# A change to a kernel

A Trainium2 kernel in raw Bass. Each change is traced through the code before it is run; then its result is given, and at the end why.

## The inputs

From the reference program:

~~~python
D_MODEL = 1024
BATCH = 1
SEQ = 256
DEPTH = 1
GRID_W = 64
CTX_LEN = 256
N_MIXERS = 2
N_CONV_LAYERS = (DEPTH + N_MIXERS - 1) // N_MIXERS
N_DELTA_LAYERS = DEPTH // N_MIXERS
CONV_WIDTH = 31
DN_HEADS = 8
DN_HEAD_DIM = D_MODEL // DN_HEADS
DN_SHORT_CONV = 5
DN_CHUNK = 64
N_DIRS = 2
DN_QKV = 3 * D_MODEL
DN_IN = 4 * D_MODEL + 2 * N_DIRS * DN_HEADS
FFN_HIDDEN = 4 * D_MODEL
EPS = 1e-6
DEPTH_2 = 2
BLOCK_Q = 128
MLA_HEADS = 6
MLA_Q_LORA = 384
MLA_KV_LORA = 256
MLA_NOPE = 64
MLA_ROPE = 32
MLA_V = 64
ROPE_THETA = 10000.0
DSA_HEADS = 5
DSA_DIM = 64
IDX_HEADS = 8
IDX_DIM = 64
DSA_TOPK = 256
SB_HEADS = 5
SB_DIM = 64
REL_BUCKETS = 32
REL_MAX_DIST = 128
D_FF = -(-8 * D_MODEL // (3 * 256)) * 256
PLE_DIM = 256
MIX_WIDTH = MLA_HEADS * MLA_V + DSA_HEADS * DSA_DIM + SB_HEADS * SB_DIM
D_IN = sum(IN_SPLITS)
_drawn_inputs = setup_inputs
def setup_inputs(seed=0):
    out = dict(first_inputs(seed))
    for name, value in second_inputs(seed + 1).items():
        if name != "x":
            out[name + "_2"] = value
    return out
def setup_inputs(seed=0):
    import zlib
    import numpy as np
    out = dict(_drawn_inputs(seed))
    spreads = {}
    factors = {'norm1_g': 5.307,
     'norm2_g': 3.363,
     'conv_b_pw1': 5.529,
     'conv_b_dw': 3.539,
     'conv_ln_g': 4.745,
     'conv_ln_b': 5.328,
     'conv_b_pw2': 4.036,
     'mla_q_norm_2': 7.229,
     'mla_kv_norm_2': 3.897,
     'ple_norm_2': 4.545}
    for name, (base, spread) in spreads.items():
        noise = np.random.default_rng([zlib.crc32(name.encode()), seed]).standard_normal(out[name].shape)
        drawn = base * np.exp(spread * noise) if base else spread * noise
        out[name] = __import__('jax').numpy.asarray(drawn.astype(out[name].dtype))
    for name, factor in factors.items():
        out[name] = (out[name] * factor).astype(out[name].dtype)
    return out
~~~

## The kernel

This version passes the check below. Parts that the changes do not touch are left out, as marked.

~~~python
from contextlib import ExitStack
import numpy as np
import concourse.bass as bass
from concourse import mybir
F32 = mybir.dt.float32
F32R = mybir.dt.float32r
BF16 = mybir.dt.bfloat16
ALU = mybir.AluOpType
ACT = mybir.ActivationFunctionType
AX = mybir.AxisListType
P = 128
D = 1024
KT = D // P
SEQ = 256
NB = SEQ // P
EPS = 1e-6
LAYERS = 2
SEG = 64
SEGS = SEQ // SEG
TAPS = 31
HALO = TAPS // 2
PADDED = SEG + 2 * HALO
FFN1 = 4 * D
MLP_CHUNK = 512
MLP_CHUNKS = FFN1 // MLP_CHUNK
HM, NOPE, ROPE, VD = 6, 64, 32, 64
HALF = ROPE // 2
QK = NOPE + ROPE
QL, KVL = 384, 256
HD = 5
HI = 8
HS = 5
DH = 64
TOPK = 64
BUCKETS, MAX_DIST = 32, 128
DFF = 2816
FF_CHUNK = 256
FF_CHUNKS = DFF // FF_CHUNK
PLE = 256
SLOT = 2048
RAW_SLOTS = 4
SPLIT_SLOTS = 3
LOOKAHEAD = SPLIT_SLOTS - 1
NEG = -1.0e30
TAKEN = -3.0e38
IDX_COLS = HI * DH + DH + HI
MLA_COLS = QL + KVL + ROPE
DSA_COLS = (HD + 2) * DH
SV = HS * DH
SB_COLS = 2 * (HS - 1) * DH
SV_COLS = SV + 2 * DH
UQ_COLS = HM * QK
UKV_COLS = HM * (NOPE + VD)
ORDER5 = [0, 2, 1, 3, 4]
ORDER8 = [0, 2, 1, 3, 4, 6, 5, 7]
ORDER8_B0 = [0, 2, 4, 6, 1, 3, 5, 7]
def plan_units():
    units = []
    def add(stage, n, kts, cols, split=True):
        k0 = 0
        for i, k in enumerate(kts):
            units.append(dict(stage=stage, n=n, part=i, k0=k0, kts=k, cols=cols, split=split))
            k0 += k
    for v in range(2):
        for q in range(4):
            add(("mod", v), q, [KT], 256, split=False)
    for f in range(KT):
        add("pw1", f, [KT], 256)
    for v in range(2, 6):
        for q in range(4 if v < 5 else 0):
            add(("mod", v), q, [KT], 256, split=False)
    add("pw2", 0, [2] * 4, D)
    for q in range(4):
        add(("mod", 5), q, [KT], 256, split=False)
    for j in range(MLP_CHUNKS + 1):
        if j < MLP_CHUNKS:
            add("w1", j, [4, 4], MLP_CHUNK)
        if j:
            add("w2", j - 1, [2, 2], D)
    for layer in range(LAYERS):
        add(("mla", layer), 0, [3, 3, 2], MLA_COLS)
        add(("idx", layer), 0, [3, 3, 2], IDX_COLS)
        add(("dsa", layer), 0, [4, 4], DSA_COLS)
        add(("uq", layer), 0, [QL // P], UQ_COLS)
        add(("ukv", layer), 0, [KVL // P], UKV_COLS)
        add(("sb", layer), 0, [4, 4], SB_COLS)
        add(("sv", layer), 0, [4, 4], SV_COLS)
        add(("wo", layer), 0, [2] * 4, D)
        for j in range(FF_CHUNKS + 1):
            if j < FF_CHUNKS:
                add(("gu", layer), j, [4, 4], 2 * FF_CHUNK)
            if j:
                add(("dn", layer), j - 1, [2], D)
        add(("proj", layer), 0, [PLE // P], D)
        add(("gate", layer), 0, [2] * 4, D)
    at, split, landed = 0, 0, [0] * RAW_SLOTS
    for i, u in enumerate(units):
        u["index"] = i
        u["offset"] = at
        at += P * u["kts"] * u["cols"]
        u["slot"] = i % RAW_SLOTS
        landed[u["slot"]] += 16
        u["landed"] = landed[u["slot"]]
        if u["split"]:
            u["s"] = split
            split += 1
    return units, at
UNITS, STREAM = plan_units()
SPLIT = [u for u in UNITS if u["split"]]
def units_of(stage, n=0):
    return [u for u in UNITS if u["stage"] == stage and u["n"] == n]
def last_of(stage, n=0):
    return units_of(stage, n)[-1]
C_ID, C_TRI, C_OPEN, C_CAUSAL, C_STRICT = (i * P for i in range(5))
C_COS = C_STRICT + P
C_SIN = C_COS + NB * HALF
C_HOT = C_SIN + NB * HALF
HOT = 3 * P
C_END = C_HOT + HOT
POOL_TILES = (0, 1, 2)
DVE_GROUPS = ((3, 4), (5, 6))
PE_TILE = 7
ROWS = ("b_mod1", "b_mod0", "b_mod2", "b_mod3", "b_mod4", "b_mod5", "norm1_g", "b_pw2")
PRODUCTS = 2
GATES = 4
DIAGONALS = 16
LOW_ROW = 32
V_C, V_BPW1, V_BDW, V_LNG, V_LNB, V_DW = 0, 8, 24, 32, 40, 48
V_END = V_DW + KT * TAPS
def build(nc, stream, x, p_t, vectors, rows, rel, consts, out):
    ctx = ExitStack()
    with ctx:
        def sb(name, shape, dt=F32):
            return ctx.enter_context(nc.sbuf_tensor(name, shape, dt))
        def sem(name):
            return ctx.enter_context(nc.semaphore(name))
# ... lines 137 to 172 left out
        ps = ctx.enter_context(nc.psum_tensor("ps", [P, 8, 512], F32))
        def carve(table, start=0):
            views, at = {}, start
            for name, size in table:
                views[name] = scratch[:, at:at + size]
                at += size
            assert at <= 16512, at
            return views
        one = carve([("upad", KT * SEGS * PADDED), ("sig", GATES * SEQ), ("cv", KT * SEQ), ("rs", SEQ), ("sq", KT * SEQ), ("csb", KT * P), ("shift", D),
                     ("g1", D), ("g2", D), ("vec", V_END), ("ones", P), ("rbb", HD * P)])
        upad = one["upad"].rearrange("p (f s t) -> p f s t", f=KT, s=SEGS)
        sig = one["sig"].rearrange("p (b t) -> p b t", b=GATES)
        cv = one["cv"].rearrange("p (f t) -> p f t", f=KT)
        sq = one["sq"].rearrange("p (f t) -> p f t", f=KT)
        csb = one["csb"].rearrange("p (k m) -> p k m", k=KT)
        vec = one["vec"]
        rows_raw = one["cv"][0:LOW_ROW + len(ROWS), KT * SEQ - D:]
        brows = gh[0:LOW_ROW + len(ROWS)].rearrange("p k m -> p (k m)")[:, 0:D]
        pick = gl[0:LOW_ROW + len(ROWS)].rearrange("p k m -> p (k m)")[:, 0:len(ROWS) * P].rearrange("p (i m) -> p i m", i=len(ROWS))
        dw = vec[:, V_DW:V_END].rearrange("p (f k) -> p f k", f=KT)
        hid1 = one["sq"][:, 0:NB * MLP_CHUNK].rearrange("p (b c) -> p b c", b=NB)
        taps = one["sq"][:, 0:PRODUCTS * len(POOL_TILES) * SEQ].rearrange("p (i f t) -> p i f t", i=PRODUCTS, f=len(POOL_TILES))
        diagonals = xs[:].rearrange("p b (i m) -> p (b i) m", m=P)
        rbb = one["rbb"][0:BUCKETS + 1, :].rearrange("p (h m) -> p h m", h=HD)
        rb = one["cv"][0:BUCKETS + 1, 0:HD]
        hot = one["cv"][0:BUCKETS + 1, 512:512 + HOT]
        toep = one["sq"][:, 0:HD * 3 * P].rearrange("p (h d) -> p h d", h=HD)
        two = carve([("Z", 3072), ("X", 2304), ("Y", 2304), ("iqT", 4 * SEQ), ("ikT", SEQ), ("work", 3 * P),
                     ("dT", 3 * SEQ), ("dkT", SEQ), ("dv", NB * DH), ("sT", 6 * SEQ), ("sv", NB * SV),
# ... lines 202 to 218 left out
        work = [two["work"][:, 0:P], two["work"][:, P:3 * P]]
        dT = two["dT"].rearrange("p (t q) -> p t q", t=3)
        dkT = two["dkT"]
        dv = two["dv"].rearrange("p (b d) -> p b d", b=NB)
        sT = two["sT"].rearrange("p (t q) -> p t q", t=6)
        sv = two["sv"].rearrange("p (b c) -> p b c", b=NB)
        mv = two["mv"].rearrange("p (b h d) -> p b h d", b=NB, h=HM)
        qT = two["qT"].rearrange("p (h q) -> p h q", h=HM)
        kT = two["kT"].rearrange("p (h q) -> p h q", h=HM)
        three = carve([("pp", NB * D), ("sg", NB * D), ("hid", NB * FF_CHUNK), ("silu", NB * FF_CHUNK), ("pT", 2 * SEQ)])
        pp = three["pp"].rearrange("p (b c) -> p b c", b=NB)
        sg = three["sg"].rearrange("p (b c) -> p b c", b=NB)
        hid2 = three["hid"].rearrange("p (b c) -> p b c", b=NB)
        silu2 = three["silu"].rearrange("p (b c) -> p b c", b=NB)
        pT = three["pT"].rearrange("p (t q) -> p t q", t=2)
        skew = nc.dram_tensor("skew", (HD, P * 3 * P), F32, kind="Internal").ap()
        landed = [sem(f"landed{i}") for i in range(RAW_SLOTS)]
        names = """used hi_done lo_done in_consts in_vec in_x in_rows in_rel in_gain in_lora in_p in_skew out_skew
        masks_done init_p silu_c csb_done relb_ps toep_done relb_done mod_evac gain_row gain_ps mod_mid scaled
        pick_done sumsq var_done rstd_done h_ready xs_mid xs_ready xT_ps xh_ready xl_ready sig_done glu_done
        tap_ready tap_added diag_ready diag_used conv_first tile_done tile_biased conv_step mean_ps cent_done
        sq_done var_ps deviation ln_scale ln_done silu_done yh_done yl_done pw2_ps res_step w1_ps relu_done
        hid_done hidT_ps gh_done gl_done mlp_ps iqT_done ikd_done iw_done ikT_ps ikT_done isc_ps relu_i isc_step
        topk_step sel_done lora_sq lora_var lora_rstd cn_done kr_done cnT_ps dsa_evac q7_done kv_done sb_evac
        sv_evac rope_t rope_done kf_done qkT_ps qT_done kT_done m_sc m_max m_nm m_exp m_inv m_pT_ps m_pT m_o
        mix_m s_z s_abs c4_evac s_e s_ln s_sp s_zs s_w s_o mix_s d_sc d_b d_s d_nm d_exp d_inv d_pT_ps d_pT d_o
        mix_d wo_ps gu_ps silu_g hid_g dn_ps ph_done pl_done proj_ps proj_evac0 proj_evac1 gate_ps sig_g gmul
        outs""".split()
        S = {n: sem(n) for n in names}
        block = ctx.enter_context(nc.Block())
        def product(eng, stage, n=0):
            eng.wait_ge(S["used"], last_of(stage, n)["index"] + 1)
        def block_product(eng, first, value, b, stage, n=0):
            if b == 0:
                eng.wait_ge(S[first], value)
            else:
                product(eng, stage, n)
        EMBED_AT = 4
        SB_GROUPS = ((slice(0, 3), slice(5, 8)), (slice(3, 5), slice(0, 2)))
        MOD_BANK = [0, 2, 0, 2, 4, 6]
        NORMS = 3 + 3 * LAYERS + 1
        LAST = NORMS - 1
        def nval(n, b):
            return 2 * n + b + 1
        def deferred(n):
            return 3 < n < LAST and n % 3 != 0
        def hval(n, b):
            return 2 * (n - 1) + b + 1
        def xsval(n, b):
            return 2 * (n if n < 2 else n - 1) + b + 1
        def tval(t, b):
            return 2 * t + b + 1
        def norm_of(t):
            return t if t < 2 else 3 + 3 * ((t - 2) // 4) + (0, None, 1, 2)[(t - 2) % 4]
        def before_T(t):
            if t == 0:
                return None
            if t == 1:
                return last_of("pw2")
            layer, k = (t - 2) // 4, (t - 2) % 4
            if k == 0:
                return last_of("w1", MLP_CHUNKS - 1) if layer == 0 else last_of(("gate", layer - 1))
            return (None, last_of(("sv", layer)), last_of(("wo", layer)), last_of(("gu", layer), FF_CHUNKS - 1))[k]
        GAIN_ROWS = ["norm1_g", "norm2_g", "final_g"] + [f"{k}{l}" for l in range(LAYERS) for k in ("attn", "ffn", "ple")] + ["final"]
        @block.sync
        def _(sp):
            def weights(units):
                for u in units:
                    if u["index"] >= RAW_SLOTS:
                        old = UNITS[u["index"] - RAW_SLOTS]
                        if old["split"]:
                            sp.wait_ge(S["lo_done"], old["s"] + 1)
                        else:
                            sp.wait_ge(S["used"], old["index"] + 1)
                    n = u["kts"] * u["cols"]
                    src = stream[u["offset"]:u["offset"] + P * n].rearrange("(p n) -> p n", p=P)
                    sp.dma_start(raw[:, u["slot"], 0:n], src).then_inc(landed[u["slot"]], 16)
            def row(dst, name, s):
                sp.dma_start(dst, rows[name].partition_broadcast(P)).then_inc(S[s], 16)
            def gain_row(n):
                if n >= 2:
                    sp.wait_ge(S["xs_ready"] if n - 2 != 2 else S["h_ready"],
                               xsval(n - 2, 1) if n - 2 != 2 else hval(3, 1))
                row(gain[:, n % 2, :], GAIN_ROWS[n], "in_gain")
            def lora_row(layer):
                if layer:
                    sp.wait_ge(S["cn_done"], 4 * layer)
                row(lora_gain[:], f"lora{layer}", "in_lora")
# ... lines 307 to 323 left out
            first += 6
            at = units_of(("mod", 2), 0)[0]["index"]
            weights(UNITS[first:at])
            gain_row(1)
# ... lines 328 to 353 left out
        def _(act):
            fed = [0]
            def feed(unit, ahead=LOOKAHEAD):
                while fed[0] < min(unit["s"] + 1 + ahead, len(SPLIT)):
                    u = SPLIT[fed[0]]
                    act.wait_ge(landed[u["slot"]], u["landed"])
                    if u["s"] >= SPLIT_SLOTS:
                        act.wait_ge(S["used"], SPLIT[u["s"] - SPLIT_SLOTS]["index"] + 1)
                    n = u["kts"] * u["cols"]
                    nc.scalar.activation(hi[:, u["s"] % SPLIT_SLOTS, 0:n], raw[:, u["slot"], 0:n],
                                         ACT.Copy).then_inc(S["hi_done"], 1)
                    fed[0] += 1
            def squares(n):
                for b in range(NB):
                    if n:
                        act.wait_ge(S["h_ready"], hval(n, b))
                    else:
                        act.wait_ge(S["in_x"], 16)
                        act.wait_ge(S["init_p"], 2)
                    k = 2 * (n % 2) + b
                    dump = sg if deferred(n) else xs
                    nc.scalar.activation(dump[:, b, :], h[:, b, :], ACT.Square,
                                         accum_out=ss[:, k:k + 1]).then_inc(S["sumsq"], 1)
            def high_T(t):
                if before_T(t):
                    act.wait_ge(S["used"], before_T(t)["index"] + 1)
                for b in range(NB):
                    bank = 4 + 2 * b
                    act.wait_ge(S["xT_ps"], tval(t, b))
                    nc.scalar.activation(xh[:, :, b * P:(b + 1) * P],
                                         ps[:, bank:bank + 2, :].rearrange("p a (k m) -> p (a k) m", k=4),
                                         ACT.Copy).then_inc(S["xh_ready"], 1)
# ... lines 386 to 396 left out
            def tap_products(k):
                made = k - 1
                if k and made >= PRODUCTS:
                    act.wait_ge(S["tap_added"], made - PRODUCTS + 1)
                for i, f in enumerate(POOL_TILES):
                    src = upad[:, f, :, k:k + SEG]
                    dst = taps[:, made % PRODUCTS, i, :] if k else cv[:, f, :]
                    bias_ = vec[:, V_BDW + f:V_BDW + f + 1] if k == 0 else 0.0
                    ins = nc.scalar.activation(dst.rearrange("p (s t) -> p s t", s=SEGS), src, ACT.Identity,
                                               scale=dw[:, f, k:k + 1], bias=bias_)
                    ins.then_inc(S["tap_ready"] if k else S["conv_first"], 1)
            def diagonal(k):
                if k == 0:
                    act.wait_ge(S["xT_ps"], 2)
                if k >= DIAGONALS:
                    act.wait_ge(S["diag_used"], k - DIAGONALS + 1)
                nc.scalar.activation(diagonals[:, k % DIAGONALS, :], ident, ACT.Copy,
                                     scale=dw[:, PE_TILE, k:k + 1]).then_inc(S["diag_ready"], 1)
            def mod_copy(dst, v):
                product(act, ("mod", v), 3)
                nc.scalar.activation(dst, ps[:, MOD_BANK[v]:MOD_BANK[v] + 2, :].rearrange("p a c -> p (a c)"),
                                     ACT.Copy).then_inc(S["mod_evac"], 1)
            done = 0
            for f in range(KT):
                feed(units_of("pw1", f)[0], min(LOOKAHEAD, KT - 1 - f))
# ... lines 422 to 424 left out
                nc.scalar.activation(sig[:, f % GATES, :], ps[:, 4 + f % 4, SEQ:2 * SEQ], ACT.Sigmoid,
                                     bias=vec[:, V_BPW1 + KT + f:V_BPW1 + KT + f + 1]).then_inc(S["sig_done"], 1)
                if f >= POOL_TILES[-1]:
                    if f == POOL_TILES[-1]:
                        act.wait_ge(S["glu_done"], POOL_TILES[-1] + 1)
                        act.wait_ge(S["out_skew"], 16)
                    for k in range(done, done + 2):
                        tap_products(k)
                    done += 2
            made = 0
            for k in range(done, TAPS):
                tap_products(k)
                goal = min(TAPS, -(-TAPS * (k + 1 - done) // (TAPS - done)))
                for i in range(made, goal):
                    diagonal(i)
                made = goal
                if k == (done + TAPS) // 2:
                    mod_copy(one["g1"], 2)
            mod_copy(one["shift"], 3)
            act.wait_ge(S["tile_done"], 1)
            nc.scalar.activation(cv[:, PE_TILE, :], ps[:, 5, 0:SEQ], ACT.Identity,
                                 bias=vec[:, V_BDW + PE_TILE:V_BDW + PE_TILE + 1]).then_inc(S["tile_biased"], 1)
            for i in range(2):
                act.wait_ge(S["cent_done"], i + 1)
                half = slice(i * KT // 2, (i + 1) * KT // 2)
                nc.scalar.activation(sq[:, half, :], cv[:, half, :], ACT.Square).then_inc(S["sq_done"], 1)
            feed(units_of("pw2")[0], 0)
            act.wait_ge(S["var_ps"], 1)
            nc.scalar.activation(one["rs"], ps[:, 7, 0:SEQ], ACT.Sqrt, bias=epsilon[:]).then_inc(S["deviation"], 1)
            feed(units_of("pw2")[0], 1)
            act.wait_ge(S["used"], last_of("pw1", KT - 1)["index"] + 1)
            for i in range(KT // 2):
                act.wait_ge(S["ln_done"], i + 1)
                for f in (2 * i, 2 * i + 1):
                    nc.scalar.activation(sq[:, f, :], cv[:, f, :], ACT.Silu, scale=vec[:, V_LNG + f:V_LNG + f + 1],
                                         bias=vec[:, V_LNB + f:V_LNB + f + 1]).then_inc(S["silu_done"], 1)
                act.wait_ge(S["silu_done"], 2 * (i + 1))
                pair = slice(2 * i, 2 * i + 2)
                nc.scalar.activation(xh[:, pair, :], sq[:, pair, :], ACT.Copy).then_inc(S["yh_done"], 1)
            feed(last_of("pw2"), 0)
            squares(1)
            feed(last_of("w1", 0), 0)
            mod_copy(one["g2"], 5)
            high_T(1)
            for j in range(MLP_CHUNKS):
                feed(last_of("w1", j))
                for b in range(NB):
                    block_product(act, "w1_ps", j + 1, b, "w1", j)
                    if j:
                        act.wait_ge(S["hidT_ps"], 2 * (j - 1) + b + 1)
                    nc.scalar.activation(hid1[:, b, :], ps[:, 4 + b, :], ACT.Relu).then_inc(S["relu_done"], 1)
                    act.wait_ge(S["relu_done"], 2 * j + b + 1)
                    nc.scalar.activation(hid1[:, b, :], hid1[:, b, :], ACT.Square).then_inc(S["hid_done"], 1)
                if j:
                    feed(last_of("w2", j - 1))
                    act.wait_ge(S["used"], last_of("w2", j - 1)["index"] + 1)
                for b in range(NB):
                    act.wait_ge(S["hidT_ps"], 2 * j + b + 1)
                    nc.scalar.activation(gh[:, 0:4, b * P:(b + 1) * P], ps[:, 6 + b, :].rearrange("p (k m) -> p k m", k=4),
                                         ACT.Copy).then_inc(S["gh_done"], 1)
            feed(last_of("w2", MLP_CHUNKS - 1))
            squares(2)
            ghv = 2 * MLP_CHUNKS
            for layer in range(LAYERS):
                n, t = 3 + 3 * layer, 2 + 4 * layer
                squares(n)
                feed(units_of(("mla", layer))[0])
                high_T(t)
                feed(last_of(("mla", layer)))
                product(act, ("mla", layer))
                for b in range(NB):
                    nc.scalar.activation(cn[:, b, 0:QL], ps[:, 2 * b, 0:QL], ACT.Square,
                                         accum_out=lss[:, b, 0:1]).then_inc(S["lora_sq"], 1)
                    nc.scalar.activation(cn[:, b, QL:QL + KVL], ps[:, 2 * b + 1, 0:KVL], ACT.Square,
                                         accum_out=lss[:, b, 1:2]).then_inc(S["lora_sq"], 1)
                for b in range(NB):
                    nc.scalar.activation(q7[:, b, HM, NOPE:QK], ps[:, 2 * b + 1, KVL:KVL + ROPE],
                                         ACT.Copy).then_inc(S["kr_done"], 1)
                feed(last_of(("idx", layer)))
                last_g = last_of("w2", MLP_CHUNKS - 1) if layer == 0 else last_of(("proj", layer - 1))
                act.wait_ge(S["used"], last_g["index"] + 1)
                act.wait_ge(S["cnT_ps"], layer + 1)
# ... lines 507 to 627 left out
        def _(pool):
            nc.gpsimd.memset(pow_half[:], -0.5).then_inc(S["init_p"], 1)
            nc.gpsimd.memset(neg_ones[:], -1.0).then_inc(S["init_p"], 1)
            nc.gpsimd.memset(one["ones"], 1.0 / D).then_inc(S["init_p"], 1)
            nc.gpsimd.memset(epsilon[:], EPS).then_inc(S["init_p"], 1)
            nc.gpsimd.memset(upad, 0.0).then_inc(S["init_p"], 1)
            pool.wait_ge(S["init_p"], 5)
            def rstds(n):
                for b in range(NB):
                    k = 2 * (n % 2) + b
                    pool.wait_ge(S["sumsq"], nval(n, b))
                    nc.gpsimd.tensor_scalar(var[:, k:k + 1], ss[:, k:k + 1], 1.0 / D, EPS, ALU.mult,
                                            ALU.add).then_inc(S["var_done"], 1)
                    pool.wait_ge(S["var_done"], nval(n, b))
                    nc.gpsimd.tensor_tensor(rstd[:, k:k + 1], var[:, k:k + 1], pow_half[:, 0:1],
                                            ALU.pow).then_inc(S["rstd_done"], 1)
# ... lines 644 to 666 left out
        def _(dve):
            fed = [0]
            def feed(unit, ahead=LOOKAHEAD):
                while fed[0] < min(unit["s"] + 1 + ahead, len(SPLIT)):
                    u = SPLIT[fed[0]]
                    n = u["kts"] * u["cols"]
                    slot = u["s"] % SPLIT_SLOTS
                    dve.wait_ge(S["hi_done"], u["s"] + 1)
                    nc.vector.tensor_tensor(lo[:, slot, 0:n], raw[:, u["slot"], 0:n], hi[:, slot, 0:n].bitcast(F32),
                                            ALU.subtract).then_inc(S["lo_done"], 1)
                    fed[0] += 1
# ... lines 678 to 690 left out
            def low_T(t):
                for b in range(NB):
                    bank = 4 + 2 * b
                    dve.wait_ge(S["xh_ready"], tval(t, b))
                    sl = slice(b * P, (b + 1) * P)
                    nc.vector.tensor_tensor(xl[:, :, sl], ps[:, bank:bank + 2, :].rearrange("p a (k m) -> p (a k) m", k=4),
                                            xh[:, :, sl].bitcast(F32), ALU.subtract).then_inc(S["xl_ready"], 1)
            def mod_gain(v, n):
                product(dve, ("mod", v), 3)
                src = ps[:, MOD_BANK[v]:MOD_BANK[v] + 2, :].rearrange("p a c -> p (a c)")
                nc.vector.scalar_tensor_tensor(out=gain[:, n, :], in0=src, scalar=1.0, in1=gain[:, n, :], op0=ALU.add,
                                               op1=ALU.mult).then_inc(S["mod_mid"], 1)
                dve.wait_ge(S["mod_mid"], n + 1)
# ... lines 704 to 735 left out
            def gate_values(f):
                feed(units_of("pw1", f)[0], min(LOOKAHEAD, KT - 1 - f))
                dve.wait_ge(S["sig_done"], f + 1)
                nc.vector.scalar_tensor_tensor(out=upad[:, f, :, HALO:HALO + SEG],
                                               in0=ps[:, 4 + f % 4, 0:SEQ].rearrange("p (s t) -> p s t", s=SEGS),
                                               scalar=vec[:, V_BPW1 + f:V_BPW1 + f + 1],
                                               in1=sig[:, f % GATES, :].rearrange("p (s t) -> p s t", s=SEGS),
                                               op0=ALU.add, op1=ALU.mult).then_inc(S["glu_done"], 1)
# ... lines 744 to 773 left out
            dve.wait_ge(S["deviation"], 1)
            nc.vector.reciprocal(one["rs"], one["rs"]).then_inc(S["ln_scale"], 1)
            dve.wait_ge(S["ln_scale"], 1)
            def low_silu(i):
                pair = slice(2 * i, 2 * i + 2)
                dve.wait_ge(S["yh_done"], i + 1)
                nc.vector.tensor_tensor(xl[:, pair, :], sq[:, pair, :], xh[:, pair, :].bitcast(F32),
                                        ALU.subtract).then_inc(S["yl_done"], 1)
            for i in range(KT // 2):
                pair = cv[:, 2 * i:2 * i + 2, :]
# ... lines 784 to 791 left out
            rstep = [0]
            def residual(done, value, stage, index, scale_row, n=None):
                for b in range(NB):
                    block_product(dve, done, value, b, stage, index)
# ... lines 796 to 801 left out
                    else:
# ... lines 803 to 805 left out
                        nc.vector.tensor_tensor(h[:, b, :], xs[:, b, :], h[:, b, :], ALU.add).then_inc(S["h_ready"], 1)
            dve.wait_ge(S["mod_evac"], 1)
            residual("pw2_ps", 1, "pw2", 0, one["g1"])
            dve.wait_ge(S["mod_evac"], 2)
            normalise(1)
            feed(units_of("w1", 0)[0], 0)
# ... lines 812 to 821 left out
            feed(last_of("w2", MLP_CHUNKS - 1))
            dve.wait_ge(S["mod_evac"], 3)
            residual("mlp_ps", 1, "w2", MLP_CHUNKS - 1, one["g2"])
            normalise(2)
            for layer in range(LAYERS):
# ... lines 827 to 867 left out
                def top_keys(r0, r1):
                    for r in range(r0, r1):
                        for b in (1, 0):
                            if r:
                                dve.wait_ge(S["topk_step"], tstep[0] - 1)
                            nc.vector.max(top8[:, b, :], work[b]).then_inc(S["topk_step"], 1)
                            tstep[0] += 1
                        for b in (1, 0):
                            dve.wait_ge(S["topk_step"], tstep[0] - 1)
                            nc.vector.match_replace(work[b], top8[:, b, :], work[b], TAKEN).then_inc(S["topk_step"], 1)
                            tstep[0] += 1
# ... lines 879 to 929 left out
                def mix_out(name, o, banks, at, heads, inv, between=None):
                    for i, b in enumerate((1, 0)):
                        if i and between:
                            between()
                        dve.wait_ge(S[o], 2 * layer + i + 1)
                        dst = xs[:, b, at:at + heads * DH].rearrange("p (h d) -> p h d", h=heads)
                        src = ps[:, banks[b], 0:heads * DH].rearrange("p (h d) -> p h d", h=heads)
                        if inv is None:
                            nc.vector.tensor_copy(dst, src).then_inc(S[name], 1)
                        else:
                            r = row_inv[:, heads * b:heads * (b + 1)].rearrange("p (h a) -> p h a", a=1)
                            nc.vector.tensor_tensor(dst, src, r.broadcast_to([P, heads, DH]), ALU.mult).then_inc(S[name], 1)
                mix_out("mix_m", "m_o", [3, 2], 0, HM, True, between=lambda: top_keys(7, TOPK // 8))
                def softplus(g):
                    heads, banks = SB_GROUPS[g]
                    dve.wait_ge(S["s_ln"], len(SB_GROUPS) * layer + g + 1)
                    nc.vector.scalar_tensor_tensor(out=sbt[:, heads, :], in0=ps[:, banks, 0:3 * P], scalar=0.0,
                                                   in1=sbt[:, heads, :], op0=ALU.max, op1=ALU.add).then_inc(S["s_sp"], 1)
# ... lines 948 to 1017 left out
        def _(pe):
            def used(ins, u):
                ins.then_inc(S["used"], 1)
            def parts(u):
                n = u["kts"] * u["cols"]
                s = u["s"] % SPLIT_SLOTS
                pe.wait_ge(S["lo_done"], u["s"] + 1)
                return (hi[:, s, 0:n].rearrange("p (k c) -> p k c", k=u["kts"]),
                        lo[:, s, 0:n].rearrange("p (k c) -> p k c", k=u["kts"]))
            def three(out, ah, al, wh, wl, start, stop, skip=False, activation_first=True):
                ins = None
                passes = ((ah, wh), (al, wh), (ah, wl))
                for i, (a, w) in enumerate(passes):
                    l, r = (a, w) if activation_first else (w, a)
                    ins = nc.tensor.matmul(out, l, r, start=start and i == 0, stop=stop and i == 2,
                                           skip_group_check=skip)
                return ins
            def token_major(units, ah, al, columns, place, done=None, opened=False, waits=None):
                k_total = sum(u["kts"] for u in units)
                for u in units:
                    wh, wl = parts(u)
                    for b in range(NB):
                        if waits:
                            waits(u, b)
                        sl = slice(b * P, (b + 1) * P)
                        for k in range(u["kts"]):
                            kk = u["k0"] + k
                            for i, c in enumerate(columns):
                                ins = three(place(b, i), ah[:, kk, sl], al[:, kk, sl], wh[:, k, c], wl[:, k, c],
                                            start=kk == 0 and not opened, stop=kk == k_total - 1)
                        if u is units[-1] and done and b == 0:
                            done(ins)
                    used(ins, u)
            def transposes_T(t, before=None):
                norm = norm_of(t) if t >= 2 and (t - 2) % 4 != 1 or t < 2 else None
                for b in range(NB):
                    bank = 4 + 2 * b
                    if norm is not None:
                        pe.wait_ge(S["xs_ready"], xsval(norm, b))
                    if before:
                        before(b)
                    for k in range(KT):
                        ins = nc.tensor.transpose(ps[:, bank + k // 4, (k % 4) * P:(k % 4 + 1) * P],
                                                  xs[:, b, k * P:(k + 1) * P], ident)
                    ins.then_inc(S["xT_ps"], 1)
            def xT(t):
                def waits(u, b):
                    if u["part"] == 0:
                        pe.wait_ge(S["xl_ready"], tval(t, b))
                return waits
            def mod_vector(v, q0=0, q1=4):
                bank = MOD_BANK[v]
                for q in range(q0, q1):
                    u = units_of(("mod", v), q)[0]
                    pe.wait_ge(landed[u["slot"]], u["landed"])
                    w = raw[:, u["slot"], :].rearrange("p (k c) -> p k c", k=KT)
                    dst = ps[:, bank + q // 2, (q % 2) * 256:(q % 2 + 1) * 256]
                    for k in range(KT):
                        nc.tensor.matmul(dst, csb[:, k, :], w[:, k, :], start=(k == 0), stop=False)
                    if v == 0 and q == 0:
                        pe.wait_ge(S["pick_done"], 3)
                    ins = nc.tensor.matmul(dst, pick[:, v, :], brows[:, q * 256:(q + 1) * 256], start=False, stop=True)
                    used(ins, u)
            pe.wait_ge(S["csb_done"], 1)
            mod_vector(0, 0, 1)
            for i in range(2):
                ins = nc.tensor.matmul(ps[:, 4 + i, :], pick[:, ROWS.index("norm1_g"), :], brows[:, i * 512:(i + 1) * 512],
                                       start=True, stop=True)
            ins.then_inc(S["gain_ps"], 1)
            mod_vector(0, 1, 4)
            mod_vector(1)
            transposes_T(0)
            pe.wait_ge(S["relb_done"], 1)
            for head in range(HD):
                at = 0
                while at < HOT:
                    bank, c = (head * HOT + at) // 512, (head * HOT + at) % 512
                    n = min(HOT - at, 512 - c)
                    ins = nc.tensor.matmul(ps[:, bank, c:c + n], rbb[:, head, :], hot[:, at:at + n], start=True, stop=True)
                    at += n
            ins.then_inc(S["relb_ps"], 1)
            for f in range(KT):
                u = units_of("pw1", f)[0]
                wh, wl = parts(u)
                if f == 0:
                    pe.wait_ge(S["xl_ready"], tval(0, 1))
                if f >= 4:
                    pe.wait_ge(S["glu_done"], f - 3)
                for k in range(KT):
                    for c in range(2):
                        cs = slice(c * P, (c + 1) * P)
                        out_ = ps[:, 4 + f % 4, c * SEQ:(c + 1) * SEQ]
                        for i, (a, w) in enumerate(((xh, wh), (xl, wh), (xh, wl))):
                            ins = nc.tensor.matmul(out_, w[:, k, cs], a[:, k, :], start=(k == 0 and c == 0 and i == 0),
                                                   stop=(k == KT - 1 and i == 2), skip_group_check=True)
                used(ins, u)
            pe.wait_ge(S["toep_done"], 1)
            mod_vector(2)
            def tile_taps(k0, k1):
                for k in range(k0, k1):
                    pe.wait_ge(S["diag_ready"], k + 1)
                    ins = nc.tensor.matmul(ps[:, 5, 0:SEQ], diagonals[:, k % DIAGONALS, :], upad[:, PE_TILE, :, k:k + SEG],
                                           start=(k == 0), stop=(k == TAPS - 1))
                    ins.then_inc(S["diag_used"] if k < TAPS - 1 else S["tile_done"], 1)
            pe.wait_ge(S["glu_done"], KT)
            tile_taps(0, DIAGONALS)
            mod_vector(3)
            mod_vector(4, 0, 2)
            tile_taps(DIAGONALS, TAPS)
            pe.wait_ge(S["init_p"], 5)
            order = DVE_GROUPS[0] + POOL_TILES + (PE_TILE,) + DVE_GROUPS[1]
            for i, f in enumerate(order):
                if f == PE_TILE:
                    pe.wait_ge(S["tile_biased"], 1)
                elif f in POOL_TILES:
                    pe.wait_ge(S["tap_added"], TAPS - 1)
                else:
                    pe.wait_ge(S["conv_step"], TAPS * (2 if f in DVE_GROUPS[0] else 4))
                ins = nc.tensor.matmul(ps[:, 6, 0:SEQ], one["ones"], cv[:, f, :], start=(i == 0), stop=(i == KT - 1))
            ins.then_inc(S["mean_ps"], 1)
            mod_vector(4, 2, 3)
            for f in range(KT):
                pe.wait_ge(S["sq_done"], 1 + f // (KT // 2))
                ins = nc.tensor.matmul(ps[:, 7, 0:SEQ], one["ones"], sq[:, f, :], start=(f == 0), stop=(f == KT - 1))
            ins.then_inc(S["var_ps"], 1)
            mod_vector(4, 3, 4)
            halves = [slice(0, 512), slice(512, 1024)]
            pe.wait_ge(S["mod_evac"], 2)
            for b in range(NB):
                for i, c in enumerate(halves):
                    nc.tensor.matmul(ps[:, 2 * b + i, :], pick[:, ROWS.index("b_pw2"), :], brows[:, c], start=True, stop=False)
            token_major(units_of("pw2"), xh, xl, halves, lambda b, i: ps[:, 2 * b + i, :],
                        done=lambda ins: ins.then_inc(S["pw2_ps"], 1), opened=True,
                        waits=lambda u, b: pe.wait_ge(S["yl_done"], u["part"] + 1))
            mod_vector(5)
            pe.wait_ge(S["mod_evac"], 3)
            transposes_T(1)
            def w2_product(j):
                pe.wait_ge(S["gl_done"], 2 * j + 2)
                units = units_of("w2", j)
                for u in units:
                    wh, wl = parts(u)
                    for b in range(NB):
                        sl = slice(b * P, (b + 1) * P)
                        for k in range(u["kts"]):
                            kk = u["k0"] + k
                            for i, c in enumerate(halves):
                                ins = three(ps[:, 2 * b + i, :], gh[:, kk, sl], gl[:, kk, sl], wh[:, k, c], wl[:, k, c],
                                            start=(j == 0 and kk == 0), stop=(j == MLP_CHUNKS - 1 and kk == 3))
                        if j == MLP_CHUNKS - 1 and u is units[-1] and b == 0:
                            ins.then_inc(S["mlp_ps"], 1)
                    used(ins, u)
            for j in range(MLP_CHUNKS):
                xw = xT(1)
                def waits(u, b, j=j):
                    if j == 0:
                        xw(u, b)
                    if j and u["part"] == 0:
                        pe.wait_ge(S["relu_done"], 2 * (j - 1) + b + 1)
                token_major(units_of("w1", j), xh, xl, [slice(0, MLP_CHUNK)], lambda b, i: ps[:, 4 + b, :],
                            done=lambda ins: ins.then_inc(S["w1_ps"], 1), waits=waits)
                if j:
                    w2_product(j - 1)
                for b in range(NB):
                    pe.wait_ge(S["hid_done"], 2 * j + b + 1)
                    if j:
                        pe.wait_ge(S["gl_done"], 2 * (j - 1) + b + 1)
                    for k in range(4):
                        ins = nc.tensor.transpose(ps[:, 6 + b, k * P:(k + 1) * P], hid1[:, b, k * P:(k + 1) * P], ident)
                    ins.then_inc(S["hidT_ps"], 1)
            w2_product(MLP_CHUNKS - 1)
            for layer in range(LAYERS):
                t = 2 + 4 * layer
                glv = 2 * MLP_CHUNKS + (1 + 2 * FF_CHUNKS) * layer
                transposes_T(t)
                units = units_of(("mla", layer))
                for u in units:
                    wh, wl = parts(u)
                    for b in range(NB):
                        if u["part"] == 0:
                            pe.wait_ge(S["xl_ready"], tval(t, b))
                        sl = slice(b * P, (b + 1) * P)
# ... lines 1200 to 1205 left out
                for u in units_of(("idx", layer)):
                    wh, wl = parts(u)
                    for k in range(u["kts"]):
                        kk = u["k0"] + k
                        for c in range(4):
                            cs = slice(c * P, (c + 1) * P)
                            for i, (a, w) in enumerate(((xh, wh), (xl, wh), (xh, wl))):
                                nc.tensor.matmul(ps[:, 4 + c // 2, (c % 2) * SEQ:(c % 2 + 1) * SEQ], w[:, k, cs], a[:, kk, :],
                                                 start=(kk == 0 and c % 2 == 0 and i == 0), stop=(kk == KT - 1 and i == 2),
                                                 skip_group_check=True)
                        for b in range(NB):
# ... lines 1217 to 1232 left out
                for u in units:
                    wh, wl = parts(u)
                    for k in range(u["kts"]):
                        kk = u["k0"] + k
                        for c in range(3):
                            cs = slice(c * P, (c + 1) * P)
                            for i, (a, w) in enumerate(((xh, wh), (xl, wh), (xh, wl))):
                                nc.tensor.matmul(ps[:, 6 + c // 2, (c % 2) * SEQ:(c % 2 + 1) * SEQ], w[:, k, cs], a[:, kk, :],
                                                 start=(kk == 0 and c % 2 == 0 and i == 0), stop=(kk == KT - 1 and i == 2),
                                                 skip_group_check=True)
                        for b in range(NB):
                            sl = slice(b * P, (b + 1) * P)
                            for i, (a, w) in enumerate(((xh, wh), (xl, wh), (xh, wl))):
                                ins = nc.tensor.matmul(ps[:, 7, SEQ + b * DH:SEQ + (b + 1) * DH], a[:, kk, sl],
                                                       w[:, k, 3 * P:DSA_COLS], start=False,
                                                       stop=(kk == KT - 1 and i == 2), skip_group_check=True)
                    used(ins, u)
                def lora_product(stage, cols, k0):
                    u = units_of((stage, layer))[0]
                    wh, wl = parts(u)
                    for b in range(NB):
                        sl = slice(b * P, (b + 1) * P)
                        for k in range(u["kts"]):
                            for i in range(2):
                                c = slice(i * cols // 2, (i + 1) * cols // 2)
                                ins = three(ps[:, 2 * b + i, 0:cols // 2], gh[:, k0 + k, sl], gl[:, k0 + k, sl],
                                            wh[:, k, c], wl[:, k, c], start=k == 0, stop=k == u["kts"] - 1)
                    used(ins, u)
# ... lines 1261 to 1278 left out
                for u in units_of(("sb", layer)):
                    wh, wl = parts(u)
                    for k in range(u["kts"]):
                        kk = u["k0"] + k
                        for c in range(4):
                            cs = slice(c * P, (c + 1) * P)
                            for i, (a, w) in enumerate(((xh, wh), (xl, wh), (xh, wl))):
                                ins = nc.tensor.matmul(ps[:, 6 + c // 2, (c % 2) * SEQ:(c % 2 + 1) * SEQ], w[:, k, cs], a[:, kk, :],
                                                       start=(kk == 0 and c % 2 == 0 and i == 0),
                                                       stop=(kk == KT - 1 and i == 2), skip_group_check=True)
                    used(ins, u)
                pe.wait_ge(S["rope_done"], 2 * layer + 2)
# ... lines 1291 to 1302 left out
                ins.then_inc(S["qkT_ps"], 1)
                def values_unit(part):
                    u = units_of(("sv", layer))[part]
                    wh, wl = parts(u)
                    places = ((0, 7, 0, 0, SV), (1, 7, SV, 0, 3 * DH), (1, 6, SEQ, 3 * DH, SV))
                    for k in range(u["kts"]):
                        kk = u["k0"] + k
                        for i, (a, w) in enumerate(((xh, wh), (xl, wh), (xh, wl))):
                            nc.tensor.matmul(ps[:, 6, 0:SEQ], w[:, k, SV:SV_COLS], a[:, kk, :], start=(kk == 0 and i == 0),
                                             stop=(kk == KT - 1 and i == 2), skip_group_check=True)
                            for b, bank, at, c0, c1 in places:
                                ins = nc.tensor.matmul(ps[:, bank, at:at + c1 - c0], a[:, kk, b * P:(b + 1) * P], w[:, k, c0:c1],
                                                       start=(kk == 0 and i == 0 and b == 0),
                                                       stop=(kk == KT - 1 and i == 2), skip_group_check=True)
                    used(ins, u)
                pe.wait_ge(S["sb_evac"], 2 * (layer + 1))
# ... lines 1319 to 1323 left out
                for b in (1, 0):
                    nk = P * (b + 1)
                    for hh in range(HM):
                        at = hh * nk
                        bank = (0 if b else 3) + at // 512
                        nc.tensor.matmul(ps[:, bank, at % 512:at % 512 + nk], qT[0:QK, hh, b * P:(b + 1) * P], kT[0:QK, hh, 0:nk],
                                         start=True, stop=False, skip_group_check=True)
                        at += nk - P
                        ins = nc.tensor.matmul(ps[:, bank, at % 512:at % 512 + P], ident16[:], masks16[:, 0, :],
                                               start=False, stop=True, skip_group_check=True)
                    ins.then_inc(S["m_sc"], 1)
                values_unit(1)
# ... lines 1336 to 1343 left out
                def group_heads(g):
                    heads, banks = SB_GROUPS[g]
                    return [(hh, banks.start + hh - heads.start) for hh in range(heads.start, heads.stop)]
                def logits(g):
                    for hh, bank in group_heads(g):
                        r, tq, tk = rows_of[hh]
                        nc.tensor.matmul(ps[:, bank, 0:2 * P], sT[r, tk, 0:P], sT[r, tq, :], start=True, stop=False,
                                         skip_group_check=True)
                        nc.tensor.matmul(ps[:, bank, 2 * P:3 * P], sT[r, tk, P:2 * P], sT[r, tq, P:2 * P], start=False,
                                         stop=False, skip_group_check=True)
                        for c in (0, 2):
                            ins = nc.tensor.matmul(ps[:, bank, c * P:(c + 1) * P], ident16[:], masks16[:, 1, :], start=False,
                                                   stop=True, skip_group_check=True)
                    ins.then_inc(S["s_z"], 1)
                def logit_sums(g):
                    pe.wait_ge(S["s_sp"], len(SB_GROUPS) * layer + g + 1)
                    for hh, bank in group_heads(g):
                        for dst, w, src in ((slice(0, P), tri, slice(0, P)), (slice(P, 2 * P), tri, slice(P, 2 * P)),
                                            (slice(P, 2 * P), neg_ones[:], slice(2 * P, 3 * P)),
                                            (slice(2 * P, 3 * P), tri, slice(2 * P, 3 * P))):
                            ins = nc.tensor.matmul(ps[:, bank, dst], w, sbt[:, hh, src], start=False, stop=True,
                                                   skip_group_check=True)
                    ins.then_inc(S["s_zs"], 1)
# ... lines 1367 to 1388 left out
                def dsa_logits(b):
                    nk = P * (b + 1)
                    for slot, head in enumerate(ORDER5):
                        r = slice(DH * (head % 2), DH * (head % 2) + DH)
                        ins = nc.tensor.matmul(ps[:, (2 if b else 5) + slot // 2, (slot % 2) * SEQ:(slot % 2) * SEQ + nk],
                                               dT[r, head // 2, b * P:(b + 1) * P], dkT[r, 0:nk], start=True, stop=True)
                    ins.then_inc(S["d_sc"], 1)
# ... lines 1396 to 1432 left out
                token_major(units_of(("wo", layer)), xh, xl, halves, lambda b, i: ps[:, 2 * b + i, :],
                            done=lambda ins: ins.then_inc(S["wo_ps"], 1), waits=xT(t + 1))
                transposes_T(t + 2)
                def dn_product(j):
# ... lines 1437 to 1449 left out
                for j in range(FF_CHUNKS):
                    xw = xT(t + 2)
                    k_ = FF_CHUNKS * layer + j
                    def waits(u, b, j=j, k_=k_):
                        if j == 0:
                            xw(u, b)
                        elif u["part"] == 0:
                            pe.wait_ge(S["hid_g"], 2 * (k_ - 1) + b + 1)
                    token_major(units_of(("gu", layer), j), xh, xl, [slice(0, 512)], lambda b, i: ps[:, 4 + b, :],
                                done=lambda ins: ins.then_inc(S["gu_ps"], 1), waits=waits)
                    if j == 1:
                        pe.wait_ge(S["h_ready"], hval(4 + 3 * layer, 1))
# ... lines 1462 to 1482 left out
                used(ins, u)
                transposes_T(t + 3, before=lambda b: pe.wait_ge(S[f"proj_evac{b}"], layer + 1))
                xw3 = xT(t + 3)
                token_major(units_of(("gate", layer)), xh, xl, halves, lambda b, i: ps[:, 2 * b + i, :],
                            done=lambda ins: ins.then_inc(S["gate_ps"], 1), waits=xw3)
def bucket_table():
    d = (2 * P - 1 - np.arange(HOT)).astype(np.int64)
# ... lines 1490 to 1516 left out
    def put(stage, n, w):
        for u in units_of(stage, n):
            part = w[u["k0"] * P:(u["k0"] + u["kts"]) * P]
            assert part.shape[1] == u["cols"]
            flat[u["offset"]:u["offset"] + part.size] = part.reshape(u["kts"], P, u["cols"]).transpose(1, 0, 2).reshape(-1)
# ... lines 1522 to 1560 left out
    stack.update(b_pw2=g("conv_b_pw2")[0], norm1_g=g("norm1_g")[0])
# ... lines 1562 to 1577 left out
def kernel(**inputs):
    import concourse.bacc as bacc
    from concourse.bass_utils import run_bass_kernel_spmd as run
    nc = bacc.Bacc("TRN2", target_bir_lowering=False, num_devices=1)
    arrays = lay_out(inputs)
    aps = {n: nc.dram_tensor(n, a.shape, mybir.dt.from_np(a.dtype), kind="ExternalInput").ap() for n, a in arrays.items()}
    rows = {n[4:]: ap for n, ap in aps.items() if n.startswith("row_")}
    out = nc.dram_tensor("out", (SEQ, D), F32, kind="ExternalOutput").ap()
    build(nc, aps["stream"], aps["x"], aps["p_t"], aps["vectors"], rows, aps["rel"], aps["consts"], out)
    r = run(nc, [arrays], core_ids=[0])
    return r.results[0]["out"].reshape(1, SEQ, D)
~~~

## The check

Each version is built for the chip and then run in the instruction-level simulator with its race detector on. The run must end, and the outputs must be finite and agree with the reference within bounds. A version can fail by a data race, a semaphore race, a deadlock, NaN or inf, wrong values, a read of memory that it has not written, or a refusal by the build. The simulator fills memory that was never written with NaN and refuses most reads of bytes that still belong to an earlier tile.

## Change 1, to the kernel above

~~~diff
--- before.py
+++ after.py
@@ -67,11 +67,9 @@
     for f in range(KT):
         add("pw1", f, [KT], 256)
     for v in range(2, 6):
-        for q in range(4 if v < 5 else 0):
+        for q in range(4):
             add(("mod", v), q, [KT], 256, split=False)
     add("pw2", 0, [2] * 4, D)
-    for q in range(4):
-        add(("mod", 5), q, [KT], 256, split=False)
     for j in range(MLP_CHUNKS + 1):
         if j < MLP_CHUNKS:
             add("w1", j, [4, 4], MLP_CHUNK)
@@ -255,7 +253,7 @@
                 product(eng, stage, n)
         EMBED_AT = 4
         SB_GROUPS = ((slice(0, 3), slice(5, 8)), (slice(3, 5), slice(0, 2)))
-        MOD_BANK = [0, 2, 0, 2, 4, 6]
+        MOD_BANK = [0, 2, 0, 2, 4, 2]
         NORMS = 3 + 3 * LAYERS + 1
         LAST = NORMS - 1
         def nval(n, b):
@@ -461,10 +459,11 @@
                 act.wait_ge(S["silu_done"], 2 * (i + 1))
                 pair = slice(2 * i, 2 * i + 2)
                 nc.scalar.activation(xh[:, pair, :], sq[:, pair, :], ACT.Copy).then_inc(S["yh_done"], 1)
+                if i == 0:
+                    mod_copy(one["g2"], 5)
             feed(last_of("pw2"), 0)
             squares(1)
             feed(last_of("w1", 0), 0)
-            mod_copy(one["g2"], 5)
             high_T(1)
             for j in range(MLP_CHUNKS):
                 feed(last_of("w1", j))
@@ -1124,6 +1123,9 @@
             mod_vector(3)
             mod_vector(4, 0, 2)
             tile_taps(DIAGONALS, TAPS)
+            mod_vector(4, 2, 4)
+            pe.wait_ge(S["mod_evac"], 2)
+            mod_vector(5, 0, 2)
             pe.wait_ge(S["init_p"], 5)
             order = DVE_GROUPS[0] + POOL_TILES + (PE_TILE,) + DVE_GROUPS[1]
             for i, f in enumerate(order):
@@ -1135,22 +1137,24 @@
                     pe.wait_ge(S["conv_step"], TAPS * (2 if f in DVE_GROUPS[0] else 4))
                 ins = nc.tensor.matmul(ps[:, 6, 0:SEQ], one["ones"], cv[:, f, :], start=(i == 0), stop=(i == KT - 1))
             ins.then_inc(S["mean_ps"], 1)
-            mod_vector(4, 2, 3)
+            mod_vector(5, 2, 3)
             for f in range(KT):
                 pe.wait_ge(S["sq_done"], 1 + f // (KT // 2))
                 ins = nc.tensor.matmul(ps[:, 7, 0:SEQ], one["ones"], sq[:, f, :], start=(f == 0), stop=(f == KT - 1))
             ins.then_inc(S["var_ps"], 1)
-            mod_vector(4, 3, 4)
+            mod_vector(5, 3, 4)
             halves = [slice(0, 512), slice(512, 1024)]
-            pe.wait_ge(S["mod_evac"], 2)
-            for b in range(NB):
+            def open_pw2(b):
                 for i, c in enumerate(halves):
                     nc.tensor.matmul(ps[:, 2 * b + i, :], pick[:, ROWS.index("b_pw2"), :], brows[:, c], start=True, stop=False)
+            def pw2_waits(u, b):
+                pe.wait_ge(S["yl_done"], u["part"] + 1)
+                if u["part"] == 0 and b == 1:
+                    pe.wait_ge(S["mod_evac"], 3)
+                    open_pw2(1)
+            open_pw2(0)
             token_major(units_of("pw2"), xh, xl, halves, lambda b, i: ps[:, 2 * b + i, :],
-                        done=lambda ins: ins.then_inc(S["pw2_ps"], 1), opened=True,
-                        waits=lambda u, b: pe.wait_ge(S["yl_done"], u["part"] + 1))
-            mod_vector(5)
-            pe.wait_ge(S["mod_evac"], 3)
+                        done=lambda ins: ins.then_inc(S["pw2_ps"], 1), opened=True, waits=pw2_waits)
             transposes_T(1)
             def w2_product(j):
                 pe.wait_ge(S["gl_done"], 2 * j + 2)
~~~

### Trace

1. The hunks in order.
 - `plan_units`: the four ("mod", 5) units move from after pw2 to before it. Stream offsets, indices and `landed` totals shift.
 - `MOD_BANK`: vector 5 goes from banks 6-7 to banks 2-3.
 - ACT: `mod_copy(one["g2"], 5)` moves into the silu loop at i == 0. It reads PSUM banks 2-3 and takes `mod_evac` to 3.
 - PE after `tile_taps(DIAGONALS, TAPS)`: `mod_vector(4, 2, 4)`, a wait `mod_evac` >= 2 and `mod_vector(5, 0, 2)` are added ahead of the mean.
 - PE around the variance: quarters 2 and 3 of vector 4 are replaced by quarters 2 and 3 of vector 5.
 - PE at pw2: the `mod_evac` >= 2 wait goes. The opening matmuls split, with b = 0 at once and b = 1 behind `mod_evac` >= 3 inside `pw2_waits`. The late `mod_vector(5)` and its following wait go.

2. Unit order against PE order. Indices: mod 0 and 1 take 0-7, pw1 8-15, mod 2 16-19, mod 3 20-23, mod 4 24-27, mod 5 28-31, pw2 32-35, w1 chunk 0 36-37. PE consumes mod 2, mod 3, mod 4 q0-1, mod 4 q2-3, mod 5 q0-1, q2, q3, pw2. That is index order, so `used` equal to index + 1 keeps its meaning. Slots are i % 4: mod 5 q0 (28) uses slot 0 after mod 4 q0 (24), and pw2 part 0 (32) uses slot 0 after mod 5 q0. `u["landed"]` is recomputed from the same list.

3. Can the new load order starve a feed? ACT reaches `feed(units_of("pw2")[0], 0)` before its `var_ps` wait. Unit 32 loads after `used` >= 29, which mod 5 q0 gives before the mean. The next feed adds unit 33, needing `used` >= 30 from mod 5 q1, also before the mean. The wait for `mod_evac` >= 2 on PE is met by ACT's `mod_copy(one["shift"], 3)`, which needs only mod 3 and the end of ACT's own tap loop. PE has by then finished all tile taps, so that loop's `diag_used` waits are fed. No cycle appears. The rest of the sync queue's weight calls is left out, so its slicing is not judged.

4. Which banks does vector 4 write? `bank = MOD_BANK[v]` gives 4, and `dst = ps[:, bank + q // 2, (q % 2) * 256:(q % 2 + 1) * 256]`.
 - q = 0: bank 4, columns 0-255.
 - q = 1: bank 4, columns 256-511.
 - q = 2: bank 5, columns 0-255.
 - q = 3: bank 5, columns 256-511.
 Each quarter begins with `start=(k == 0)`.

5. Who holds bank 5 at that time? `tile_taps` accumulates 31 matmuls into `ps[:, 5, 0:SEQ]`, columns 0-255: k = 0-15 before mod 3, k = 16-30 after `mod_vector(4, 0, 2)`. The last one, k = 30, increments `tile_done`. ACT then runs `act.wait_ge(S["tile_done"], 1)` and `nc.scalar.activation(cv[:, PE_TILE, :], ps[:, 5, 0:SEQ], ...)`, incrementing `tile_biased`. The evacuation is therefore an ACT read of exactly the columns that mod 4 q2 overwrites.

6. What keeps mod 4 q2 behind that read? Before the change q2 followed the mean loop, in which PE executes `pe.wait_ge(S["tile_biased"], 1)` at f == PE_TILE. That position closed the hazard. After the change PE goes straight from the k = 30 tap to `mod_vector(4, 2, 4)`. Its only printed wait is `pe.wait_ge(landed[u["slot"]], u["landed"])` for unit 26, slot 2. That load needs `used` >= 23 (mod 3 q2, unit 22), raised well before the last taps. It involves neither `tile_done` nor `tile_biased`. The `pick_done` wait is only for v == 0. The `mod_evac` >= 2 wait stands after both quarters, and ACT's shift copy precedes its tile read in any case, so it could not cover the read even if placed earlier.

7. The schedule by hand. ACT issues diagonals up to 30, then the shift copy, then waits on `tile_done`. PE finishes tap 30 and next streams mod 4 q2, k = 0, with start set, into bank 5 columns 0-255. `tile_done` wakes ACT to read the same columns. PE's write and ACT's read have no semaphore between them in the write-after-read direction. The Trainium skill (PSUM) states that TensorE writing and ScalarE reading one bank × quadrant at once raises a collision, disjoint columns included, and that the hardware does not arbitrate. Thus q3 in columns 256-511 is exposed as well. If q2 gets ahead, `cv[:, 7, :]` receives modulation sums instead of the convolution, which is wrong data too.

8. Vector 5 in banks 2-3. Vector 3 used them; its copy is `mod_evac` 2, awaited before `mod_vector(5, 0, 2)`. Quarters 0-1 go to bank 2, 2-3 to bank 3. ACT's g2 copy waits for `product(act, ("mod", 5), 3)`, meaning `used` >= 32, which mod 5 q3 posts after the variance without needing ACT's silu loop. This reuse is ordered.

9. Opening pw2. `open_pw2(0)` writes banks 0-1, whose vector 2 was evacuated by `mod_evac` 1, covered by the earlier wait for 2. For b = 1 at part 0, PE waits `yl_done` >= 1 and `mod_evac` >= 3 before writing banks 2-3. ACT issues the g2 copy right after `yh_done` 1 and 2 of i = 0's pair step, with no dependence on b = 1. No deadlock, and the b = 1 opening precedes its own products, with `opened=True` keeping later starts off.

10. `transposes_T(1)` writes banks 4-7. Vector 5 no longer lives in 6-7, and `mod_evac` 3 has been awaited in `pw2_waits`. Vector 4 in banks 4-5 is read by DVE; `normalise` is left out, so that ordering is not settled here, and nothing rests on it.

11. Weighing. The stream, slots, bank 2-3 reuse and pw2 opening hold. The fault is the moved `mod_vector(4, 2, 4)`: it writes bank 5 columns 0-255 without the `tile_biased` wait that used to precede it, against ACT's read of the tile convolution. The missing order exists on every schedule, and the two accesses become ready at the same event, so the race detector should report it ahead of any value comparison. The forecast is a data race on PSUM bank 5.

Verdict before the run: it fails with a data race (chance of passing: 3 in 100).

### Result

The version failed with a data race.

~~~text
PsumBankConflict: PSUM bank conflict (core 0): Activation READ(ps) and the earlier PE WRITE(ps) both use PSUM bank 5, partitions 0-31, and nothing orders them: the earlier instruction is PE instruction #603 and engine Activation is only synchronized with PE instructions through #602.
Prior Instruction I-4096 :  PE Matmult wait:S[landed2]>=112 out=[dt.float32@ps_set+2560:[[4096, 128], [1, 256]]] in=[dt.float32@raw_set+4096:[[8192, 128], [1, 256]], dt.float32@scratch_set+8384:[[16512, 128], [1, 128]]] start_tensor_calc=True stop_tensor_calc=False tile_size=(128, 128) tile_position=(0, 0) 
Current Instruction I-685 : ACT Activation wait:S[tile_done]>=1 out=[dt.float32@scratch_set+5824:[[16512, 128], [1, 256]]] in=[dt.float32@ps_set+2560:[[4096, 128], [1, 256]], dt.float32@scratch_set+12511:[[16512, 128], [1, 1]], 1, 0] func=ActivationFunctionType.Identity  update:S[tile_biased]++1
~~~

## Trying a fix

Steps 5 to 7 found this fault: PE instruction #603, waiting on landed2 >= 112, is the first matmul of mod 4 q2 (unit 26), and I-685 is ACT's `tile_done` read of bank 5. PE must wait on `tile_biased` before `mod_vector(4, 2, 4)`; the wait in the mean loop comes too late.

~~~diff
--- before.py
+++ after.py
@@ -1124,4 +1124,5 @@
             mod_vector(4, 0, 2)
             tile_taps(DIAGONALS, TAPS)
+            pe.wait_ge(S["tile_biased"], 1)
             mod_vector(4, 2, 4)
             pe.wait_ge(S["mod_evac"], 2)
~~~

The wait puts both quarters that write bank 5 behind ACT's read. It cannot close a cycle: before `tile_biased` ACT needs only mod 3, the tap products, the diagonals and `tile_done`, and PE has posted its share by then. The early vector 5 and the split opening of pw2 stay. What remains is a second fault behind the first, most likely in the left-out slices of the sync queue or DVE's gain read; the printed orders hold, so a pass is likely. Chance of passing: 88 in 100.

The patched version passed the check.

The passing run confirms in the simulator that the race is gone and no other fault shows; the patched version was not run on a chip. The wait cures the fault and gives up the overlap of vector 4's last quarters with ACT's tile read. The forecast's "ACT needs only mod 3" is false: `mod_copy(one["g1"], 2)` also needs mod 2. Taps and read could likely use bank 7 instead.

## Why change 1 failed

A PSUM bank stays occupied until its reader has finished, not merely until its last matmul. Before the change the mean loop's wait, met at `f == PE_TILE`, stood ahead of vector 4's last quarters.

A chip would be exposed too (not run): the Trainium skill's PSUM page gives a collision with wrong data, without arbitration. Even without overlap in time, an early write would replace the convolution sums.

The trace in hindsight. The forecast was right, and steps 5 to 7 decided it.

Step 9 is false in one count: "right after `yh_done` 1 and 2 of i = 0's pair step". One activation covers the pair, so i = 0 posts `yh_done` 1 alone; the conclusion stands.

Step 3 left the sync queue's slicing open, and step 10 left the ordering of vector 4's reader open and took DVE as that reader from unprinted lines. The patched version keeps both and passed, which settles them for the simulator. Quarter 3's exposure in step 7 is likely; the message names quarter 2's columns.

To carry over. When a matmul is moved earlier on the PE queue, list the waits it used to follow, and check that each earlier access by another engine to the PSUM bank and quadrants it writes is still ordered before it, including a read whose completion semaphore was awaited inside a later loop.
